# A change to a kernel

A Trainium2 kernel in raw Bass. Each change is traced through the code before it is run; then its result is given, and at the end why.

## The inputs

From the reference program:

~~~python
D_MODEL = 2048
BATCH = 1
SEQ = 512
DEPTH = 1
HEAD_DIM = 128
DN_HEADS = 6
DIL_HEADS = 4
NSA_HEADS = 6
DN_WIDTH = DN_HEADS * HEAD_DIM
DIL_WIDTH = DIL_HEADS * HEAD_DIM
NSA_WIDTH = NSA_HEADS * HEAD_DIM
MIX_WIDTH = DN_WIDTH + DIL_WIDTH + NSA_WIDTH
DN_CONV = 4
DN_CHUNK = 64
DT_MIN = 1e-3
DT_MAX = 1e-1
DIL_PATTERNS = ((128, 1), (512, 4), (2048, 16))
NSA_KV_GROUPS = 2
NSA_Q_PER_KV = NSA_HEADS // NSA_KV_GROUPS
CMP_LEN = 32
CMP_STRIDE = 16
CMP_HIDDEN = 256
SLC_BLOCK = 64
SLC_TOPK = 16
SLC_LOCAL = 2
SLC_Q_BLOCK = 32
WIN = 512
NSA_KV_COLS = 3 * 2 * NSA_KV_GROUPS * HEAD_DIM
NSA_GATE_COLS = 3 * NSA_HEADS
IN_COLS = 3 * DN_WIDTH + DN_WIDTH + 2 * DN_HEADS + 3 * DIL_WIDTH + NSA_WIDTH + NSA_KV_COLS + NSA_GATE_COLS
REL_BUCKETS = 32
REL_MAX_DIST = 2048
N_BIAS_HEADS = DIL_HEADS + NSA_HEADS
D_FF = 5632
FFN_CONV = 3
Q_BLOCK = 128
EPS = 1e-6
NEG = -1e30
kernel_name = 'hybrid_deltanet_dilated_nsa_convffn'
_drawn_inputs = setup_inputs
def setup_inputs(seed: int = 0) -> dict:
    key = jax.random.key(seed)
    ks = jax.random.split(key, 17)
    f32 = jnp.float32
    L = DEPTH
    def nrm(k, shape, scale):
        return jax.random.normal(k, shape, f32) * scale
    dt = jnp.exp(jax.random.uniform(ks[5], (L, DN_HEADS), f32, minval=math.log(DT_MIN), maxval=math.log(DT_MAX)))
    return {
        'x': nrm(ks[0], (BATCH, SEQ, D_MODEL), 1.0),
        'norm1_g': 1.0 + nrm(ks[1], (L, D_MODEL), 0.02),
        'w_in': nrm(ks[2], (L, D_MODEL, IN_COLS), D_MODEL ** -0.5),
        'dn_conv': nrm(ks[3], (L, DN_CONV, 3 * DN_WIDTH), DN_CONV ** -0.5),
        'dn_a_log': jnp.log(jax.random.uniform(ks[4], (L, DN_HEADS), f32, minval=1.0, maxval=16.0)),
        'dn_dt_bias': dt + jnp.log(-jnp.expm1(-dt)),
        'dn_norm_g': 1.0 + nrm(ks[6], (L, HEAD_DIM), 0.02),
        'cmp_pos': nrm(ks[7], (L, 2, CMP_LEN, HEAD_DIM), 0.02),
        'cmp_w1': nrm(ks[8], (L, 2, CMP_LEN * HEAD_DIM, CMP_HIDDEN), (CMP_LEN * HEAD_DIM) ** -0.5),
        'cmp_w2': nrm(ks[9], (L, 2, CMP_HIDDEN, HEAD_DIM), CMP_HIDDEN ** -0.5),
        'w_out': nrm(ks[10], (L, MIX_WIDTH, D_MODEL), MIX_WIDTH ** -0.5),
        'norm2_g': 1.0 + nrm(ks[11], (L, D_MODEL), 0.02),
        'ffn_up': nrm(ks[12], (L, D_MODEL, 2 * D_FF), D_MODEL ** -0.5),
        'ffn_conv': nrm(ks[13], (L, FFN_CONV, 2 * D_FF), FFN_CONV ** -0.5),
        'ffn_down': nrm(ks[14], (L, D_FF, D_MODEL), D_FF ** -0.5),
        'rel_bias': nrm(ks[15], (N_BIAS_HEADS, REL_BUCKETS), 0.2),
        'final_g': 1.0 + nrm(ks[16], (D_MODEL,), 0.02),
    }
def setup_inputs(seed=0):
    import zlib
    import numpy as np
    out = dict(_drawn_inputs(seed))
    spreads = {}
    factors = {'norm1_g': 4.112,
     'dn_norm_g': 7.334,
     'cmp_pos': 64.0,
     'norm2_g': 12.345,
     'final_g': 8.441,
     'rel_bias': 4.345}
    for name, (base, spread) in spreads.items():
        noise = np.random.default_rng([zlib.crc32(name.encode()), seed]).standard_normal(out[name].shape)
        drawn = base * np.exp(spread * noise) if base else spread * noise
        out[name] = jnp.asarray(drawn.astype(out[name].dtype))
    for name, factor in factors.items():
        out[name] = (out[name] * factor).astype(out[name].dtype)
    return out
~~~

## The kernel

This version passes the check below. Parts that the changes do not touch are left out, as marked.

~~~python
import math
from contextlib import ExitStack, contextmanager
from itertools import islice
import numpy as np
import concourse.bass as bass
from concourse import mybir
F32 = mybir.dt.float32
F32R = mybir.dt.float32r
ALU = mybir.AluOpType
ACT = mybir.ActivationFunctionType
AX = mybir.AxisListType
P = 128
SEQ = 512
D_MODEL = 2048
HD = 128
TB = SEQ // P
KT = D_MODEL // P
# ... lines 18 to 23 left out
GT = 4
N_GROUP = FT // GT
CMP_LEN, CMP_STRIDE, CMP_HID = 32, 16, 256
N_CMP = (SEQ - CMP_LEN) // CMP_STRIDE + 1
# ... lines 28 to 32 left out
QW = 512
# ... lines 34 to 37 left out
FFN_UNIT = 4 * DN_H + 3 * DIL_H + 6 * NSA_G + 2 * 4 + NSA_H + KT
# ... lines 39 to 50 left out
    def at(self, k=0, div=1, scale=1):
        v = scale * ((self.n + k) // div)
        return v if self.reg is None else self.reg * (scale * self.per // div) + v
# ... lines 54 to 61 left out
        for c, per, _ in counts:
# ... lines 63 to 68 left out
def program(nc, t):
    with ExitStack() as ctx:
        def sem(name):
            return ctx.enter_context(nc.semaphore(name))
# ... lines 73 to 77 left out
        w_raw = sb(ctx, "w_raw", [P, 2, 4 * QW])
# ... lines 79 to 82 left out
        eps_t = sb(ctx, "eps_t", [P, 1])
        one_t = sb(ctx, "one_t", [P, 1])
        bank = [ctx.enter_context(nc.psum_tensor(f"bank{i}", [P, QW], F32)) for i in range(8)]
        PB, W = bank[:4], bank[4:]
# ... lines 87 to 93 left out
        hi_done = sem("hi_done")
        lo_done = sem("lo_done")
        q_used = sem("q_used")
        pe_q, act_q, dve_q, sp_u = Count(), Count(), Count(), Count()
# ... lines 98 to 157 left out
        def project(pe, pb, kt, tiles=None):
# ... lines 159 to 162 left out
            hi, lo = (h_hi[:, kt, :], h_lo[:, kt, :]) if tiles is None else tiles[kt]
# ... lines 164 to 169 left out
        def filler(pe, units, before=None, first=0, done=0):
# ... lines 171 to 201 left out
        r_root, r_ok = sem("rms_root"), sem("rms_ok")
        with ExitStack() as c1, nc.Block() as block:
# ... lines 204 to 207 left out
            g1_in, const_ready, xh_hi, xh_lo, sq_a, ss_v = (
# ... lines 209 to 211 left out
            def _(sp):
                def x_piece(i):
                    a, e = X_PIECES[i]
                    sp.dma_start(xt[:, a:e, :], t["x_t"][:, a:e, :]).then_inc(x_in[i], 16)
                def first_quarter(i):
                    sp.dma_start(w_raw[:, 0, i * QW:(i + 1) * QW], t["weights"][0, :, i * QW:(i + 1) * QW])\
                        .then_inc(first_in[i], 16)
                x_piece(0)
                sp.dma_start(g1[:], t["g1"]).then_inc(g1_in, 16)
                for i in range(4):
                    first_quarter(i)
                    x_piece(i + 1)
                sp_u.n = 1
                load_unit(sp)
                sp.dma_start(sw[:], t["w_small"]).then_inc(in_small, 16)
                sp.dma_start(bl[:], t["bias_lhs"]).then_inc(bias_in, 16)
                sp.dma_start(oh[:], t["onehot"]).then_inc(bias_in, 16)
                sp.dma_start(cst[:], t["cst"]).then_inc(const_in, 16)
                sp.dma_start(ab[:], t["ab"]).then_inc(in_small, 16)
                load_unit(sp)
                load_unit(sp)
            @block.gpsimd
            def _(pool):
                nc.gpsimd.memset(eps_t[:], EPS).then_inc(const_ready, 1)
                nc.gpsimd.memset(one_t[:], 1.0).then_inc(const_ready, 1)
            @block.scalar
            def _(act):
# ... lines 239 to 262 left out
            def _(dve):
                dve.wait_ge(g1_in, 16)
                for i, (a, e) in enumerate(X_PIECES):
                    for kt in range(a, e):
                        dve.wait_ge(xh_hi, kt + 1)
                        nc.vector.scalar_tensor_tensor(h_lo[:, kt, :], xt[:, kt, :], g1[:, kt:kt + 1],
                                                       h_hi[:, kt, :].bitcast(F32), ALU.mult, ALU.subtract)\
                            .then_inc(xh_lo, 1)
                    if i < 4:
                        split_lo(dve, 1)
                split_lo(dve, 1)
                for c in range(1, 4):
                    split_lo(dve, 1)
                    dve.wait_ge(sq_a, c + 1)
                    if c > 1:
                        dve.wait_ge(ss_v, c - 1)
                    nc.vector.tensor_tensor(sq[:, 0:4, :], sq[:, 0:4, :], sq[:, 4 * c:4 * c + 4, :], ALU.add)\
                        .then_inc(ss_v, 1)
                split_lo(dve, 4)
                dve.wait_ge(r_root, 1)
                nc.vector.reciprocal(r_row[:], r_row[:]).then_inc(r_ok, 1)
            @block.tensor
            def _(pe):
                for u in range(2):
                    for kt in range(KT):
                        if u == 0:
                            pe.wait_ge(xh_lo, kt + 1)
                        project(pe, u, kt)
                pe.wait_ge(const_in, 16)
                pe.wait_ge(ss_v, 3)
                for k in range(4):
                    m = nc.tensor.matmul(W[3][:], ones, sq[:, k, :], start=(k == 0), stop=(k == 3))
                m.then_inc(ss_ps, 1)
                for kt in range(THIRD_EARLY):
                    project(pe, 2, kt)
        with ExitStack() as c2, nc.Block() as block:
# ... lines 299 to 305 left out
            ssq, rms = sb(c2, "dn_ssq", [P, TB]), sb(c2, "dn_rms", [P, TB])
# ... lines 307 to 367 left out
            def small_act(act):
# ... lines 369 to 372 left out
                astep(nc.scalar.activation(eb[:], sk[:, :, 0:DN_H].rearrange("p b h -> p h b"), ACT.Exp,
                                           scale=-1.0))
                astep(nc.scalar.activation(gate[:], sk[:, :, 2 * DN_H:].rearrange("p b c -> p c b"), ACT.Exp,
                                           scale=-1.0))
# ... lines 377 to 701 left out
            def _(sp):
                sp.dma_start(cwa[:], t["dn_conv"]).then_inc(par_in, 16)
                sp.dma_start(ng[:], t["dn_norm"]).then_inc(par_in, 16)
                load_unit(sp)
                sp.wait_ge(rev_sb, 2)
                sp.dma_start(row_d.ap()[:, :], rev[:]).then_inc(stored, 16)
                load_unit(sp)
                for i in range(0, 6, 2):
                    spread_bias(sp, range(i, i + 2))
                    load_unit(sp)
                spread_bias(sp, range(6, DIL_H + NSA_H))
                for h in range(DN_H):
                    load_units(sp, (16 + 16 * min(h + 1, DN_H - 1) + 12 * (h == DN_H - 1) + AHEAD + 3) // 4)
                    if h:
                        store_head(sp, h - 1)
                load_unit(sp)
                store_head(sp, DN_H - 1)
            @block.tensor
            def _(pe):
                fill = filler(pe, 4, first=2, done=THIRD_EARLY)
                fill(KT - THIRD_EARLY)
                small_pe(pe)
                bias_pe(pe)
                fill(4)
                rms_turn_pe(pe)
                small_turn_pe(pe)
                fill(8)
                cumulate_pe(pe)
                fill(1000)
                dn_pe(pe, 0, 4, first=True)
                with repeat(pe, DN_H - 2, (pe_q, 16, "dn_pe quarters")) as i:
                    dn_pe(pe, i + 1, 4)
                dn_pe(pe, DN_H - 1, 3, last=True)
            @block.scalar
            def _(act):
                act.wait_ge(in_small, 32)
                nc.scalar.activation(sw_hi[:], sw[:], ACT.Copy).then_inc(sm_hi, 1)
                silu_part(act, 0)
                small_act(act)
                split_hi(act, 2)
                dn_act(act, 0, 16, False)
                with repeat(act, DN_H - 2, (act_q, 16, "dn_act quarters"), (act_c, TICKS["dn_act"], "dn_act")) as i:
                    dn_act(act, i + 1, 16, False)
                dn_act(act, DN_H - 1, 12, True)
            @block.vector
            def _(dve):
                dve.wait_ge(sm_hi, 1)
                nc.vector.tensor_tensor(sw_lo[:], sw[:], sw_hi[:].bitcast(F32), ALU.subtract).then_inc(sm_lo, 1)
                dve.wait_ge(par_in, 32)
                for _ in conv_steps(dve, 0):
                    pass
                bias_dve(dve)
                small_dve(dve)
                gate_step(dve, 0)
                split_lo(dve, 2)
                nc.vector.memset(S[:], 0.0).then_inc(o_v, 1)
                dn_dve(dve, 0, 16, False, first=True)
                with repeat(dve, DN_H - 2, (dve_q, 16, "dn_dve quarters"), (dve_c, TICKS["dn_dve"], "dn_dve")) as i:
                    dn_dve(dve, i + 1, 16, False)
                dn_dve(dve, DN_H - 1, 12, True)
# ... lines 762 to 774 left out
        def attend_pe(pe, n, k, q, v, lg, PT, out, start, stop, fill, fills, after=None):
# ... lines 776 to 820 left out
        def attend_act(act, n, lg, nm, den, PT, first, split):
# ... lines 822 to 828 left out
            for b in range(TB):
                act.wait_ge(att_m, 4 * n + b + 1)
                nc.scalar.activation(lg[:, b, 0:(b + 1) * P], lg[:, b, 0:(b + 1) * P], ACT.Exp,
                                     bias=nm[:, b:b + 1], accum_out=den[:, b:b + 1]).then_inc(att_e, 1)
# ... lines 833 to 838 left out
        with ExitStack() as c3, nc.Block() as block:
# ... lines 840 to 871 left out
            def dil_dve(dve, n):
# ... lines 873 to 877 left out
                def bias(a, e):
# ... lines 879 to 888 left out
            def _(sp):
                load_table(sp, tab, range(DIL_H), TW_DIL)
                for n in range(DIL_H):
                    load_units(sp, (Q3 + 12 * (n + 1) + AHEAD + 3) // 4)
                    sp.wait_ge(ob_v, n + 1)
                    sp.dma_start(mix_d[DN_H + n, :, :], ob[0][:]).then_inc(stored, 16)
            @block.tensor
            def _(pe):
                with repeat(pe, DIL_H // 2, (pe_q, 24, "dil_pe quarters")) as i:
                    dil_pe(pe, 2 * i)
                    dil_pe(pe, 2 * i + 1)
            @block.scalar
            def _(act):
                with repeat(act, DIL_H // 2, (act_q, 24, "dil_act quarters")) as i:
                    dil_act(act, 2 * i)
                    dil_act(act, 2 * i + 1)
            @block.vector
            def _(dve):
                take_qk(dve, 0)
                for n in range(DIL_H):
                    dil_dve(dve, n)
# ... lines 910 to 941 left out
        with ExitStack() as c4, nc.Block() as block:
# ... lines 943 to 1054 left out
            def nsa_act(act, r, last):
# ... lines 1056 to 1070 left out
                def exps(t):
                    b = t % TB
                    act.wait_ge(att_m, 4 * n0 + t + 1)
                    nc.scalar.activation(lg[:, b, 0:(b + 1) * P], lg[:, b, 0:(b + 1) * P], ACT.Exp,
                                         bias=nm[:, b:b + 1], accum_out=den[:, b:b + 1]).then_inc(att_e, 1)
# ... lines 1076 to 1101 left out
            def take_q(dve, r):
                for g in range(NSA_G):
                    dve.wait_ge(q_used, Q_HEAD + 8 * r - 4 * (1 - g))
                    nc.vector.scalar_tensor_tensor(qs[g][:], PB[g][:], SCALE, r_row[:], ALU.mult, ALU.mult).then_inc(q_ev, 1)
# ... lines 1106 to 1109 left out
            def nsa_dve(dve, r, last):
# ... lines 1111 to 1115 left out
                def bias_of(g):
                    hd = NSA_R * g + r
                    def bias(a, e, s=1):
# ... lines 1119 to 1167 left out
                for g in range(NSA_G):
                    dve.wait_ge(att_o, N4 + 4 * r + 2 * g + 2)
                    nc.vector.tensor_copy(ob[g][:], PB[2 + g][:]).then_inc(o_v4, 1)
                dve.wait_ge(o_v4, 2 * r + 2)
            @block.sync
            def _(sp):
# ... lines 1174 to 1179 left out
                sp.wait_ge(q_used, Q_HEAD - 4)
                load_table(sp, tab, range(DIL_H, DIL_H + NSA_H), TW_NSA)
                for r in range(NSA_R):
                    load_units(sp, (Q_HEAD + 8 * min(r + 1, NSA_R - 1) + AHEAD + 3) // 4 + (r == NSA_R - 1))
                    if r == NSA_R - 1:
                        sp.wait_ge(q_used, Q_HEAD + 8 * r)
# ... lines 1186 to 1196 left out
            def _(pe):
# ... lines 1198 to 1204 left out
                def mlp_quarter(i, q):
                    s = pe_q.n % RING
                    pe.wait_ge(lo_done, pe_q.at(1))
# ... lines 1208 to 1213 left out
                    m.then_inc(q_used, 1)
# ... lines 1215 to 1263 left out
            def _(act):
                split_hi(act, 4)
                for n, (kind, u) in enumerate(KV_ORDER):
                    if kind == "unit" and u in V_UNITS:
                        act.wait_ge(q_used, unit_end(u))
                        if u in V_UNITS[2:]:
                            act.wait_ge(kv_tr, V_UNITS.index(u) - 1)
                        nc.scalar.activation(KV_DST[u], PB[u % 4][:], ACT.Copy).then_inc(v_ev, 1)
                    if kind == "mlp" and u % MLP == MLP - 1:
                        act.wait_ge(q_used, Q4 + 4 * (n + 1))
# ... lines 1274 to 1280 left out
                    if kind == "unit" and u in BLOCKS_AT:
                        i = BLOCKS_AT.index(u)
                        act.wait_ge(cb_v, i + 1)
                        nc.scalar.activation(cb_hi[i], cb, ACT.Copy).then_inc(cb_a, 1)
# ... lines 1285 to 1289 left out
            def _(dve):
# ... lines 1291 to 1295 left out
                def blocks(i):
                    for g in range(NSA_G):
                        for a in range(2):
                            src = lg[:, 2 * i + g, CMP_STRIDE * a:CMP_STRIDE * (a + N_CMP)]\
                                .rearrange("p (c l) -> p c l", l=CMP_STRIDE)
                            dst = cb[:, CMP_STRIDE * a:CMP_STRIDE * (a + 1), g * N_CMP:(g + 1) * N_CMP]\
# ... lines 1302 to 1308 left out
                def blocks_lo(i):
                    dve.wait_ge(cb_a, i + 1)
                    nc.vector.tensor_tensor(cb_lo[i], cb, cb_hi[i].bitcast(F32), ALU.subtract).then_inc(cb_l, 1)
                    dve.wait_ge(cb_l, i + 1)
                def take_unit(u):
                    dve.wait_ge(q_used, unit_end(u))
                    nc.vector.tensor_tensor(KV_DST[u], PB[u % 4][:], r_row[:], ALU.mult).then_inc(kx_ev, 1)
# ... lines 1316 to 1353 left out
        CG = D_MODEL // QW
        HALF = SEQ // 2
        FAR, FARQ = 4, 4 * FFN_UNIT
        STEPQ, N_STEP = 18, CG * (N_GROUP - 1)
        c5 = ctx.enter_context(ExitStack())
        x1 = sb(c5, "x1_t", [P, KT, SEQ])
        f_hi, f_lo = sb(c5, "w_hi_far", [P, FAR, QW], F32R), sb(c5, "w_lo_far", [P, FAR, QW], F32R)
# ... lines 1361 to 1363 left out
        g2, fg = sb(c5, "n2_g", [P, KT]), sb(c5, "fin_g", [P, KT])
        fwg = sb(c5, "ffn_wg", [P, 2, 6 * GT])
        p5, ones_f = sb(c5, "ffn_p5", [P, HALF]), sb(c5, "ffn_ones", [P, P])
# ... lines 1367 to 1381 left out
        ssq, sq = ob
        xr_in, g2_in, wo_free, h2_a, h2_v, sq_a, ss_v = (
            sem(n) for n in ("xr_in", "n2_g_in", "wo_free", "h2_a", "h2_v", "x1_sq", "x1_ss"))
        Q5 = Q_HEAD + 8 * (NSA_R - 1)
        def far_hi(act, src):
            if act_q.n >= FARQ + FAR:
                act.wait_ge(q_used, act_q.at(1 - FAR))
            nc.scalar.activation(f_hi[:, act_q.n % FAR, :], src, ACT.Copy).then_inc(hi_done, 1)
            act_q.n += 1
        def far_lo(dve, src):
            dve.wait_ge(hi_done, dve_q.at(1))
            s = dve_q.n % FAR
            nc.vector.tensor_tensor(f_lo[:, s, :], src, f_hi[:, s, :].bitcast(F32), ALU.subtract).then_inc(lo_done, 1)
            dve_q.n += 1
        def unit_hi(act, n=1):
            for _ in range(n):
                act.wait_ge(raw_in[(act_q.n // 4) % 2], act_q.at(8, div=8, scale=16))
# ... lines 1399 to 1402 left out
        def h2_high(act, d):
            nc.scalar.activation(h2(d, 0), pair3(x1[:, d, :]), ACT.Copy, scale=g2[:, d:d + 1]).then_inc(h2_a, 1)
        def h2_low(dve, d):
            dve.wait_ge(h2_a, d + 1)
            nc.vector.scalar_tensor_tensor(h2(d, 1), pair3(x1[:, d, :]), g2[:, d:d + 1], h2(d, 0).bitcast(F32),
                                           ALU.mult, ALU.subtract).then_inc(h2_v, 1)
        def square(act, d):
            act.wait_ge(ss_v, d + 1)
            nc.scalar.activation(sq[:], x1[:, d, :], ACT.Square).then_inc(sq_a, 1)
        def add_square(dve, d):
            dve.wait_ge(sq_a, d + 1)
            dve.wait_ge(ss_v, d + 1)
            nc.vector.tensor_tensor(ssq[:], ssq[:], sq[:], ALU.add).then_inc(ss_v, 1)
        def residual(dve, d):
            dve.wait_ge(q_used, Q5 + (4 * (d + 1) if d > 1 else 10 + d))
            nc.vector.tensor_tensor(x1[:, d, :], x1[:, d, :], PB[d % 4][:], ALU.add).then_inc(wo_free, 1)
            dve.wait_ge(wo_free, 4 + d + 1)
        with nc.Block() as block:
            @block.sync
            def _(sp):
                for c in range(CG):
                    sp.dma_start(x1[:, 4 * c:4 * c + 4, :], t["x_t"][:, 4 * c:4 * c + 4, :]).then_inc(xr_in, 16)
                sp.dma_start(g2[:], t["g2"]).then_inc(g2_in, 16)
                sp.dma_start(fg[:], t["final_g"]).then_inc(g2_in, 16)
                sp.dma_start(fwg[:], t["ffn_conv"][:, 0:2, :]).then_inc(g2_in, 16)
                load_units(sp, FFN_UNIT)
                load_unit(sp)
            @block.tensor
            def _(pe):
                for u, kt in WO_FRONT[len(WO_EARLY):]:
                    pe.wait_ge(m_lo, len(MIX_EARLY) if kt < MIX_LATE[0] else KT)
                    project(pe, u, kt, MIX)
                for d in range(3, KT):
                    pe.wait_ge(wo_free, d + 1)
                    for kt in range(KT):
                        project(pe, d % 4, kt, MIX)
            @block.scalar
            def _(act):
                for i in range(len(MIX_EARLY), KT):
                    mix_hi(act, i)
                for d in range(KT):
                    if d < KT - 2:
                        split_hi(act, 4 if d != 1 else 0)
                    elif d == KT - 2:
                        unit_hi(act, FAR)
                    if d < KT - 1:
                        act.wait_ge(wo_free, 4 + d + 1)
                        square(act, d)
                act.wait_ge(g2_in, 48)
                act.wait_ge(lo_done, FARQ)
                for d in range(H2A):
                    h2_high(act, d)
            @block.vector
            def _(dve):
                dve.sem_inc(wo_free, 4)
                for i in range(len(MIX_EARLY), KT):
                    mix_lo(dve, i)
                dve.wait_ge(m_lo, KT)
                nc.vector.memset(ssq[:], 0.0).then_inc(ss_v, 1)
                for d in range(KT):
                    if d < KT - 2:
                        split_lo(dve, 4 if d != 1 else 0)
                    elif d == KT - 2:
                        unit_lo(dve, FAR)
                    if d == 0:
                        dve.wait_ge(xr_in, 64)
                    if d < KT - 1:
                        residual(dve, d)
                        add_square(dve, d)
                dve.wait_ge(g2_in, 48)
                for d in range(H2A):
                    h2_low(dve, d)
        Q7 = Q5 + 16 * CG
        assert Q7 == FARQ
        QS = Q7 + 8 * GT
        QF = QS + STEPQ * N_STEP
        class Step:
            def __init__(self, k):
                self.k = k
            def at(self, mult, off):
                return mult * self.k + off
            def group(self):
                return self.k // CG + 1
# ... lines 1486 to 1493 left out
        LAST = (piece(BX11, 0), piece(BX11, 1), piece(BX12, 0), piece(BX12, 1),
# ... lines 1495 to 1497 left out
        with ExitStack() as c7, nc.Block() as block:
# ... lines 1499 to 1501 left out
            UG1_LOW, UV1_LOW, UV0_LOW = flat[:, 1:6:4, :], flat[:, 3:6:2, :], flat[:, 2:5:2, :]
            us = (ug, uv)
            r2 = r_row
            (sc_v, conv_v7, tap_a, silu7, prod_v, gh_a, gl_v, dn_free, dn_ps, taps_in, s_v, cp_a, c_v, t_hi, t_lo) = (
                sem(f"ffn_{n}") for n in ("scaled conv tap silu prod g_hi g_lo down_free down_ps taps_in "
                                          "sums copied corner t_hi t_lo").split())
# ... lines 1508 to 1518 stand in the diff
                        pe.wait_ge(wo_free, 4 + KT - 4 + u + 1)
                    else:
                        pe.wait_ge(sc_v, u - 3)
                    for kt in range(KT):
                        s = pe_q.n % FAR
                        if u == 0:
                            pe.wait_ge(h2_v, kt + 1)
                        if kt % 4 == 0:
                            pe.wait_ge(lo_done, pe_q.at(1))
                        k = slice(kt % 4 * P, (kt % 4 + 1) * P)
                        for n, (w, part) in enumerate(((f_hi, 0), (f_lo, 0), (f_hi, 1))):
                            m = nc.tensor.matmul(pair3(PB[u % 4][:]), w[:, s, k], h2(kt, part),
                                                 start=(kt == 0 and n == 0), stop=(kt == KT - 1 and n == 2))
                        if kt % 4 == 3:
                            m.then_inc(q_used, 1)
                            pe_q.n += 1
                    if u == 0:
                        pe.wait_ge(ss_v, KT + 1)
                        nc.tensor.matmul(W[0][:], ones_f[:], ssq[:], start=True, stop=True).then_inc(rms_ps, 1)
            def product_pe(pe, bank, moving, wide, fresh, done):
                both, main = bank[:], bank[:, 0:HALF]
                for half in range(2):
                    s = pe_q.n % FAR
                    pe.wait_ge(lo_done, pe_q.at(1))
                    for kt in range(4):
                        w_h, w_l = (w[:, s, kt * P:(kt + 1) * P] for w in (f_hi, f_lo))
# ... lines 1545 to 1553 left out
                    m.then_inc(q_used, 1)
                    pe_q.n += 1
            def down_quarter_pe(pe, st, group, kt):
                s = pe_q.n % FAR
                pe.wait_ge(lo_done, pe_q.at(1))
                if st.k % CG == 0:
                    pe.wait_ge(gl_v, st.at(1, kt + 1))
                x = g_tile(group, kt)
                for b in range(4):
                    if kt == 0:
                        pe.wait_ge(dn_free, st.at(4, b + 1))
                    for n, (w, part) in enumerate(((f_hi, 0), (f_lo, 0), (f_hi, 1))):
                        m = nc.tensor.matmul(W[b][:], w[:, s, b * P:(b + 1) * P], x[:, part, :],
# ... lines 1567 to 1597 stand in the diff
                pe.wait_ge(cp_a, st.at(5, 1))
                product_pe(pe, A, Y11, False, True, False)
                pe.wait_ge(c_v, st.at(3, 1))
                product_pe(pe, Bk, Y21, True, True, True)
                down_quarter_pe(pe, st, down, 0)
                pe.wait_ge(cp_a, st.at(5, 7))
                product_pe(pe, A, T2, True, False, False)
# ... lines 1605 to 1616 left out
            def tap_of(group, v, k, j):
                n = (v * 3 + k) * GT + j
                return fwg[:, group % 2, n:n + 1]
            def tap(act, v, group, j):
                nc.scalar.activation((cg, cv)[v], us[v], ACT.Copy, scale=tap_of(group, v, 2, j)).then_inc(tap_a, 1)
            def step_hi(act, st, j):
# ... lines 1623 to 1644 left out
                elif n == 16:
                    act.wait_ge(in_x22, st.at(16, IN0 + one))
                far_hi(act, SOURCES[n])
            LAST_READY = {4: (in_x21, 1), 6: (in_x22, 1), 8: (in_da, 1), 9: (in_db, 1), 10: (in_x11, 2), 12: (in_x12, 2),
                          14: (in_x21, 2)}
            def last_hi(act, n):
                if n in LAST_READY:
# ... lines 1652 to 1658 stand in the diff
                nc.scalar.activation(dst, src, ACT.Copy).then_inc(cp_a, 1)
            def step_act(act, st):
                A, C = PB[st.k % 2], PB[3]
                up, j = st.k // CG + 1, st.k % CG
                pup, pj = (up, j - 1) if j else (up - 1, GT - 1)
                def q(n):
                    return st.at(STEPQ, QS + n)
                step_hi(act, st, 4)
                step_hi(act, st, 5)
                act.wait_ge(q_used, q(2))
                copy_out(act, ug[:, 0:HALF], A[:, 0:HALF])
# ... lines 1670 to 1674 left out
                act.wait_ge(q_used, q(7))
# ... lines 1676 to 1678 left out
                act.wait_ge(q_used, q(9))
                act.wait_ge(c_v, st.at(3, 3))
                copy_out(act, p5[:], C[:, 0:HALF])
                act.wait_ge(prod_v, st.at(1, 4))
                nc.scalar.activation(g_tile(pup, pj)[:, 0, :], cg, ACT.Copy).then_inc(gh_a, 1)
# ... lines 1684 to 1688 left out
                act.wait_ge(gl_v, st.at(1, 4))
# ... lines 1690 to 1692 left out
                act.wait_ge(q_used, q(15))
# ... lines 1694 to 1699 left out
                act.wait_ge(q_used, q(18))
                copy_out(act, UV0_LOW, halves(A))
            def step_lo(dve, j):
                far_lo(dve, SOURCES[j % STEPQ])
            def scale_up(dve, v):
                nc.vector.tensor_tensor(us[v], us[v], r2[:], ALU.mult).then_inc(sc_v, 1)
            def conv_up(dve, v, done, group, j):
                dst, u = (cg, cv)[v], us[v]
                dve.wait_ge(sc_v, done)
                dve.wait_ge(tap_a, done)
                link(dve, nc.vector.scalar_tensor_tensor(dst[:, 1:SEQ], u[:, 0:SEQ - 1], tap_of(group, v, 1, j),
                                                         dst[:, 1:SEQ], ALU.mult, ALU.add))
                nc.vector.scalar_tensor_tensor(dst[:, 2:SEQ], u[:, 0:SEQ - 2], tap_of(group, v, 0, j),
                                               dst[:, 2:SEQ], ALU.mult, ALU.add).then_inc(conv_v7, 1)
# ... lines 1714 to 1717 left out
            def gate_lo(dve, n, group, j):
# ... lines 1719 to 1721 left out
                nc.vector.tensor_tensor(x[:, 1, :], cg, x[:, 0, :].bitcast(F32), ALU.subtract).then_inc(gl_v, 1)
            def down_add(dve, st, b):
                d = 4 * (st.k % CG) + b
                dve.wait_ge(q_used, st.at(STEPQ, QS + 16))
                dve.wait_ge(dn_free, st.at(4, 4 + b))
                nc.vector.tensor_tensor(x1[:, d, :], x1[:, d, :], W[b][:], ALU.add).then_inc(dn_free, 1)
            def first_sum(dve, st):
                dve.wait_ge(in_x21, st.at(16, IN0 + 16))
                dve.wait_ge(in_x22, st.at(16, IN0 + 16))
                nc.vector.tensor_tensor(BX21, BX21, BX22, ALU.add).then_inc(s_v, 1)
            def second_sum(dve, st):
                dve.wait_ge(s_v, st.at(4, 1))
                dve.wait_ge(in_x11, st.at(16, IN0 + 16))
                dve.wait_ge(lo_done, st.at(STEPQ, QS + 2))
                nc.vector.tensor_tensor(BX11, BX21, BX11, ALU.subtract).then_inc(s_v, 1)
            def fourth_sum(dve, st):
                dve.wait_ge(s_v, st.at(4, 2))
                dve.wait_ge(lo_done, st.at(STEPQ, QS + 4))
                nc.vector.tensor_tensor(BX12, BX12, BX11, ALU.subtract).then_inc(s_v, 1)
            def third_sum(dve, st):
                dve.wait_ge(lo_done, st.at(STEPQ, QS + 9))
                nc.vector.tensor_tensor(BX21, BX22, BX11, ALU.subtract).then_inc(s_v, 1)
            def added(dve, dst, src):
                link(dve, nc.vector.tensor_tensor(dst, dst, src, ALU.add))
            def corner(dve, dst, src):
                nc.vector.tensor_tensor(dst, dst, src, ALU.add).then_inc(c_v, 1)
            def step_dve(dve, st, nxt, before=True):
# ... lines 1749 to 1751 left out
                def add(b):
# ... lines 1753 to 1776 left out
                dve.wait_ge(q_used, st.at(STEPQ, QS + 4))
# ... lines 1778 to 1789 left out
                dve.wait_ge(q_used, st.at(STEPQ, QS + 12))
# ... lines 1791 to 1817 left out
            def t_high(act, T, a, src):
                nc.scalar.activation(y[:, T[a], :, 0, :], src, ACT.Copy).then_inc(t_hi, 1)
            def t_low(dve, T, a, src):
                dve.wait_ge(t_hi, 2 * T_ORDER[T] + a + 1)
                nc.vector.tensor_tensor(y[:, T[a], :, 1, :], src, y[:, T[a], :, 0, :].bitcast(F32), ALU.subtract).then_inc(t_lo, 1)
# ... lines 1823 to 1825 left out
            def t1_raw(dve, k):
                dve.wait_ge(h2_a, KT + k + 1)
                t_raw(dve, k, HALF, t1f[:, k // 4, k % 4, 1, :], t2f[:, k // 4, k % 4, 0, :])
            def t2_raw(dve, k):
                dve.wait_ge(h2_v, KT + k + 1)
                t_raw(dve, 8 + k, HALF, t2f[:, k // 4, k % 4, 1, :], t1f[:, k // 4, k % 4, 1, :])
# ... lines 1832 to 1834 left out
            def t3_raw(dve, k):
                dve.wait_ge(h2_a, KT + 8 + k + 1)
                t_raw(dve, 8 + k, HALF, t3f[:, k // 4, k % 4, :], t3f[:, k // 4, k % 4, :])
            @block.sync
            def _(sp):
                load_units(sp, FFN_UNIT + 2 * GT)
                src = t["ffn"]
                def load(dst, row, a, n, signal):
                    s = src[row, :, a * QW:(a + n) * QW] if isinstance(row, int) else \
                        src[bass.ds(row, 1), :, a * QW:(a + n) * QW].rearrange("u p n -> p (u n)")
                    sp.dma_start(dst, s).then_inc(signal, 16)
                load(piece(BD, 0), 0, 8, 1, in_da)
                load(piece(BD, 1), 0, 9, 1, in_db)
                sp.wait_ge(lo_done, QS - 4)
                load(BX11, 0, 0, 2, in_x11)
                load(BX12, 0, 2, 2, in_x12)
                sp.wait_ge(lo_done, QS)
                load(BX21, 0, 4, 2, in_x21)
                load(BX22, 0, 6, 2, in_x22)
                for s in range(N_STEP):
                    def split(n):
                        sp.wait_ge(lo_done, s * STEPQ + (QS + n))
                    split(5)
# ... lines 1858 to 1860 left out
                    if s % CG == 1 and s // CG + 2 < N_GROUP:
                        group = s // CG + 2
                        sp.wait_ge(conv_v7, 8 * (group - 1))
                        sp.dma_start(fwg[:, group % 2, :], t["ffn_conv"][:, group, :]).then_inc(taps_in, 16)
                    split(10)
                    load(piece(BD, 1), s, 11, 1, in_db)
                    split(12)
                    load(BX12, s + 1, 2, 2, in_x12)
                    split(13)
                    load(piece(BD, 0), s + 1, 8, 1, in_da)
                    split(15)
                    load(BX21, s + 1, 4, 2, in_x21)
                    split(16)
                    load(piece(BD, 1), s + 1, 9, 1, in_db)
                    split(18)
                    load(BX22, s + 1, 6, 2, in_x22)
                sp.wait_ge(lo_done, QF + 2)
                load(BX11, N_STEP, 10, 2, in_x11)
                sp.wait_ge(lo_done, QF + 4)
# ... lines 1880 to 1888 stand in the diff
                first_up_pe(pe)
# ... lines 1890 to 1904 stand in the diff
                    .then_inc(h2_a, 1)
            def t3_first(act, k):
                nc.scalar.activation(t3f[:, k // 4, k % 4, :], x1[:, k, HALF:], ACT.Copy, scale=g2[:, k:k + 1])\
                    .then_inc(h2_a, 1)
            def between_act(act, j, half, n):
                if (j, half) == (0, 1):
                    t1_first(act, 2 * n)
# ... lines 1912 to 1940 left out
            @block.scalar
            def _(act):
# ... lines 1943 to 1946 left out
                for j in range(GT):
# ... lines 1948 to 1950 left out
                    if j == 0:
                        act.wait_ge(rms_ps, 1)
                        nc.scalar.activation(r2[:], W[0][:], ACT.Sqrt, bias=eps_t[:], scale=1.0 / D_MODEL).then_inc(rms_root, 1)
                    else:
                        act.wait_ge(gl_v, j)
                    act.wait_ge(sc_v, 2 * j + 1)
                    tap(act, 0, 0, j)
                    for n in range(4):
                        if j < GT - 1:
# ... lines 1960 to 1965 left out
                    if j < GT - 1:
# ... lines 1967 to 1969 left out
                        nc.scalar.activation(g_tile(0, j)[:, 0, :], cg, ACT.Copy).then_inc(gh_a, 1)
                act.wait_ge(q_used, QS)
                act.wait_ge(cp_a, 5)
                copy_out(act, uv, PB[3][:])
                act.wait_ge(h2_v, KT + 32)
                for a in range(2):
                    t_high(act, T3, a, t3f[:, a])
# ... lines 1977 to 2008 stand in the diff
                for d in range(H2A, KT):
                    h2_low(dve, d)
                add_square(dve, KT - 1)
                for j in range(GT):
                    for n in range(4):
                        unit_lo(dve, 1)
                        between_dve(dve, j, 0, n)
                    if j == 0:
                        dve.wait_ge(rms_root, 1)
                        nc.vector.reciprocal(r2[:], r2[:]).then_inc(rms_ok, 1)
                        dve.wait_ge(rms_ok, 1)
                    dve.wait_ge(q_used, Q7 + 8 * j + 4)
                    nc.vector.tensor_tensor(ug, PB[2 * (j % 2)][:], r2[:], ALU.mult).then_inc(sc_v, 1)
                    conv_up(dve, 0, 2 * j + 1, 0, j)
                    if j < GT - 1:
# ... lines 2024 to 2026 left out
                        dve.wait_ge(q_used, Q7 + 8 * j + 8)
                        nc.vector.tensor_tensor(uv, PB[2 * (j % 2) + 1][:], r2[:], ALU.mult).then_inc(sc_v, 1)
# ... lines 2029 to 2039 left out
                dve.wait_ge(cp_a, 6)
                dve.sem_inc(c_v, 2)
                for k in range(N_STEP):
                    step_dve(dve, Step(k), Step(k + 1) if k < N_STEP - 1 else None, k > 0)
                st = Step(N_STEP)
                dve.wait_ge(cp_a, st.at(5, 6))
# ... lines 2046 to 2079 stand in the diff
    nf = np.maximum(n, 1).astype(np.float32)
    large = exact + (np.log(nf / np.float32(exact)) / np.float32(math.log(REL_MAX / exact))
                     * np.float32(BUCKETS - exact)).astype(np.int32)
    return np.where(n < exact, n, np.minimum(large, BUCKETS - 1))
def constant_tiles():
    i, j = np.arange(P)[:, None], np.arange(P)[None, :]
    def level(b):
# ... lines 2087 to 2094 left out
    for n, b in enumerate(LEVELS):
# ... lines 2096 to 2106 left out
def stream(w_in, cmp_w1, w_out, ffn_up, ffn_down):
# ... lines 2108 to 2116 left out
    for h in range(DN_H):
        for part in range(4):
            columns(w_in, part * dn_w + h * HD)
    for h in range(DIL_H):
        for part in range(3):
            columns(w_in, dil0 + part * dil_w + h * HD)
# ... lines 2123 to 2131 left out
    for u, part in enumerate(parts):
# ... lines 2133 to 2204 left out
~~~

## The check

Each version is built for the chip and then run in the instruction-level simulator with its race detector on. The run must end, and the outputs must be finite and agree with the reference within bounds. A version can fail by a data race, a semaphore race, a deadlock, NaN or inf, wrong values, a read of memory that it has not written, or a refusal by the build. The simulator fills memory that was never written with NaN and refuses most reads of bytes that still belong to an earlier tile. The race detector takes semaphore waits and drains, with what follows from them, as order. Queue order serves between TensorE's matmuls and transposes, except in the row-tile case below; on another engine it does not order a compute instruction's write after an earlier compute instruction's read, whatever the distance. It also counts as data races, when nothing orders them, two engines on one PSUM bank and 32-partition quadrant, reads included; two matmuls from different row tiles of one tiling mode into one bank and quadrant; and two Pool instructions in which different Q7 cores both read or both write the same 16 partitions, the cores being counted from each operand's start partition. A wait on an engine's compute instruction covers its earlier compute instructions. Most reads of SBUF or PSUM bytes last written under another tensor's name are refused, padding included.

## Change 1, to the kernel above

~~~diff
--- before.py
+++ after.py
@@ -1508,11 +1508,23 @@
             in_x11, in_x12, in_x21, in_x22, in_da, in_db = block_in
             IN0 = 16
             SQ_SUMMED, SQ_SLOTS = KT - 4, 8
-            OUT_PIECES = (*((d, d + 2) for d in range(0, KT - 2, 2)), (KT - 2, KT - 1), (KT - 1, KT))
-            def fin_square(d):
+            FIN_N = 2 * KT
+            OUT_PIECES = (*((0, d, d + 4) for d in range(0, KT, 4)), *((1, d, d + 2) for d in range(0, KT - 2, 2)),
+                          (1, KT - 2, KT - 1), (1, KT - 1, KT))
+            COLS = (slice(0, HALF), slice(HALF, SEQ))
+            FIRST_HALF = (*((c, kt) for c in range(2) for kt in range(GT - 1)), (0, GT - 1), (1, GT - 1),
+                          *((c, kt) for c in range(2, CG) for kt in range(GT)))
+            LAST_DONE = (*(FIRST_HALF.index((c, GT - 1)) + 1 for c in range(CG)), *(16 + GT * (c + 1) for c in range(CG)))
+            def fin_square(h, d):
                 k = d % SQ_SLOTS
-                return w_raw[:, k // 4, k % 4 * SEQ:(k % 4 + 1) * SEQ]
-            rms_ps, rms_root, rms_ok, fin_v, out_s = (sem(f"rms_{n}") for n in "sum_ps root2 ok2 scaled out".split())
+                return w_raw[:, k // 4, k % 4 * SEQ + h * HALF:k % 4 * SEQ + (h + 1) * HALF]
+            rms_ps, rms_root, rms_ok, fin_v, ss_p, out_s = (
+                sem(f"rms_{n}") for n in "sum_ps root2 ok2 scaled sum_p out".split())
+            def last_weights(q):
+                if q < FAR:
+                    return f_hi[:, (QF + q) % FAR, :], f_lo[:, (QF + q) % FAR, :]
+                a, k = (q - FAR) // 2, 2 * ((q - FAR) % 2)
+                return tuple(y[:, a, k + part].rearrange("p h n -> p (h n)") for part in range(2))
             def first_up_pe(pe):
                 for u in range(2 * GT):
                     if u < 4:
@@ -1567,31 +1579,34 @@
                                              start=(kt == 0 and n == 0), stop=(kt == GT - 1 and n == 2))
                 m.then_inc(q_used, 1)
                 pe_q.n += 1
-            def last_bank(c, b):
-                return PB[(0, 2, 3, 1)[b]] if c % 2 == 0 else W[b]
-            def last_quarter_pe(pe, c, kt):
-                s = pe_q.n % FAR
-                pe.wait_ge(lo_done, pe_q.at(1))
-                if c == 0:
-                    pe.wait_ge(gl_v, N_STEP + kt + 1)
+            def last_bank(n, b):
+                return (PB[(0, 2, 3, 1)[b]] if n % 2 == 0 else W[b])[:, 0:HALF]
+            def last_quarter_pe(pe, h, c, kt):
+                n, q = CG * h + c, GT * c + kt
+                if h == 0:
+                    pe.wait_ge(lo_done, QF + q + 1)
+                    if c == 0:
+                        pe.wait_ge(gl_v, N_STEP + kt + 1)
+                hi, lo = last_weights(q)
                 x = g_tile(N_GROUP - 1, kt)
                 for b in range(4):
                     if kt == 0:
-                        if c:
-                            pe.wait_ge(dn_free, 4 * N_STEP + 4 * (c - 1) + b + 1)
+                        if n:
+                            pe.wait_ge(dn_free, 4 * N_STEP + 4 * (n - 1) + b + 1)
+                            if (n, b) == (CG + 2, 0):
+                                pe.wait_ge(rms_root, 2)
                         elif b == 0:
                             pe.wait_ge(cp_a, 6 + 5 * (N_STEP - 1))
                         elif b < 3:
                             pe.wait_ge(c_v, 3 * N_STEP + b)
                         else:
                             pe.wait_ge(cp_a, 6 + 5 * N_STEP)
-                    for n, (w, part) in enumerate(((f_hi, 0), (f_lo, 0), (f_hi, 1))):
-                        m = nc.tensor.matmul(last_bank(c, b)[:], w[:, s, b * P:(b + 1) * P], x[:, part, :],
-                                             start=(kt == 0 and n == 0), stop=(kt == GT - 1 and n == 2))
+                    for i, (w, part) in enumerate(((hi, 0), (lo, 0), (hi, 1))):
+                        m = nc.tensor.matmul(last_bank(n, b), w[:, b * P:(b + 1) * P], x[:, part, COLS[h]],
+                                             start=(kt == 0 and i == 0), stop=(kt == GT - 1 and i == 2))
                     if kt == GT - 1 and b < 3:
                         m.then_inc(dn_ps, 1)
                 m.then_inc(q_used, 1)
-                pe_q.n += 1
             def step_pe(pe, st):
                 A, Bk, C = PB[st.k % 2], PB[2], PB[3]
                 down = st.k // CG
@@ -1652,7 +1667,13 @@
                     signal, times = LAST_READY[n]
                     per_step = 2 if signal in (in_da, in_db) else 1
                     act.wait_ge(signal, IN0 + 16 * (per_step * N_STEP + times))
-                far_hi(act, LAST[n])
+                if n == FAR:
+                    act.wait_ge(q_used, QF - 2)
+                nc.scalar.activation(last_weights(n)[0], LAST[n], ACT.Copy).then_inc(hi_done, 1)
+            def last_lo(dve, n):
+                dve.wait_ge(hi_done, QF + n + 1)
+                hi, lo = last_weights(n)
+                nc.vector.tensor_tensor(lo, LAST[n], hi.bitcast(F32), ALU.subtract).then_inc(lo_done, 1)
             def halves(bank):
                 return bank[:].rearrange("p (h n) -> p h n", h=2)
             def copy_out(act, dst, src):
@@ -1880,9 +1901,9 @@
                 load(BX12, N_STEP + 1, 0, 2, in_x12)
                 sp.wait_ge(lo_done, QF + 6)
                 load(BX21, N_STEP + 1, 2, 2, in_x21)
-                for a, e in OUT_PIECES:
-                    sp.wait_ge(fin_v, e)
-                    sp.dma_start(t["out"][:, a:e, :], x1[:, a:e, :]).then_inc(out_s, 16)
+                for h, a, e in OUT_PIECES:
+                    sp.wait_ge(fin_v, KT * h + e)
+                    sp.dma_start(t["out"][:, a:e, COLS[h]], x1[:, a:e, COLS[h]]).then_inc(out_s, 16)
                 sp.wait_ge(out_s, 16 * len(OUT_PIECES))
             @block.tensor
             def _(pe):
@@ -1890,15 +1911,23 @@
                 pe.wait_ge(t_lo, 6)
                 for k in range(N_STEP):
                     step_pe(pe, Step(k))
+                for c, kt in FIRST_HALF:
+                    last_quarter_pe(pe, 0, c, kt)
+                root = PB[0][:, HALF:]
                 for c in range(CG):
                     for kt in range(GT):
+                        if (c, kt) == (1, 2):
+                            pe.wait_ge(ss_p, KT)
+                            pe.wait_ge(dn_free, 4 + 4 * N_STEP + 4 * CG + 1)
+                            nc.tensor.matmul(root, ones_f[:], ssq[:, COLS[0]], start=True, stop=True).then_inc(rms_ps, 1)
                         if (c, kt) == (CG - 1, GT - 1):
-                            pe.wait_ge(ss_v, KT + 1 + SQ_SUMMED)
-                            nc.tensor.matmul(PB[0][:], ones_f[:], ssq[:], start=True, stop=False)
-                        last_quarter_pe(pe, c, kt)
+                            pe.wait_ge(ss_p, KT + SQ_SUMMED)
+                            pe.wait_ge(dn_free, 4 + 4 * N_STEP + 4 * (CG + 2) + 1)
+                            nc.tensor.matmul(root, ones_f[:], ssq[:, COLS[1]], start=True, stop=False)
+                        last_quarter_pe(pe, 1, c, kt)
                 for d in range(SQ_SUMMED, KT):
-                    pe.wait_ge(sq_a, KT + d + 1)
-                    m = nc.tensor.matmul(PB[0][:], ones_f[:], fin_square(d), start=False, stop=(d == KT - 1))
+                    pe.wait_ge(sq_a, 2 * KT + d + 1)
+                    m = nc.tensor.matmul(root, ones_f[:], fin_square(1, d), start=False, stop=(d == KT - 1))
                 m.then_inc(rms_ps, 1)
             def t1_first(act, k):
                 nc.scalar.activation(t2f[:, k // 4, k % 4, 0, :], x1[:, k, 0:HALF], ACT.Copy, scale=g2[:, k:k + 1])\
@@ -1977,32 +2006,61 @@
                 for k in range(N_STEP):
                     step_act(act, Step(k))
                 st = Step(N_STEP)
+                last_hi(act, 4)
+                last_hi(act, 5)
                 act.wait_ge(sc_v, st.at(2, 8))
                 tap(act, 1, N_GROUP - 1, GT - 1)
-                last_hi(act, 4)
+                last_hi(act, 6)
+                last_hi(act, 7)
                 act.wait_ge(prod_v, st.at(1, 4))
                 nc.scalar.activation(g_tile(N_GROUP - 1, GT - 1)[:, 0, :], cg, ACT.Copy).then_inc(gh_a, 1)
-                for n in range(5, 8):
+                for n in range(8, 16):
                     last_hi(act, n)
-                for d in range(KT):
-                    if d % 4 == 0 and 0 < d < KT - 4:
-                        for n in range(d + 4, d + 8):
-                            last_hi(act, n)
-                    act.wait_ge(dn_free, 4 + 4 * N_STEP + d + 1)
+                def root(h):
+                    act.wait_ge(rms_ps, 2 + h)
+                    nc.scalar.activation(r2[:, COLS[h]], PB[0][:, HALF:], ACT.Sqrt, bias=eps_t[:], scale=1.0 / D_MODEL)\
+                        .then_inc(rms_root, 1)
+                for i in range(FIN_N):
+                    h, d = i // KT, i % KT
+                    if i == KT + 4:
+                        root(0)
+                    act.wait_ge(dn_free, 4 + 4 * N_STEP + i + 1)
                     if d >= SQ_SLOTS:
-                        act.wait_ge(ss_v, KT + 1 + d - SQ_SLOTS + 1)
-                    nc.scalar.activation(fin_square(d), x1[:, d, :], ACT.Square).then_inc(sq_a, 1)
-                act.wait_ge(rms_ps, 2)
-                nc.scalar.activation(r2[:], PB[0][:], ACT.Sqrt, bias=eps_t[:], scale=1.0 / D_MODEL).then_inc(rms_root, 1)
-            def square_sum(dve, d):
-                dve.wait_ge(sq_a, KT + d + 1)
-                if d:
-                    dve.wait_ge(ss_v, KT + 1 + d)
-                    nc.vector.tensor_tensor(ssq[:], ssq[:], fin_square(d), ALU.add).then_inc(ss_v, 1)
-                else:
-                    nc.vector.tensor_copy(ssq[:], fin_square(d)).then_inc(ss_v, 1)
+                        act.wait_ge(ss_p, i - SQ_SLOTS + 1)
+                    nc.scalar.activation(fin_square(h, d), x1[:, d, COLS[h]], ACT.Square).then_inc(sq_a, 1)
+                root(1)
+            @block.gpsimd
+            def _(pool):
+                pool.wait_ge(gl_v, N_STEP + GT)
+                for i in range(KT + SQ_SUMMED):
+                    h, d = i // KT, i % KT
+                    if d == 0:
+                        continue
+                    dst = ssq[:, COLS[h]]
+                    pool.wait_ge(sq_a, KT + i + 1)
+                    if d > 1:
+                        pool.wait_ge(ss_p, i)
+                    other = fin_square(h, 0) if d == 1 else dst
+                    nc.gpsimd.tensor_tensor(dst, other, fin_square(h, d), ALU.add).then_inc(ss_p, 2 if d == 1 else 1)
             @block.vector
             def _(dve):
+                def last_add(dve, h, c):
+                    n = CG * h + c
+                    for b in range(4):
+                        if b < 3:
+                            dve.wait_ge(dn_ps, 3 * n + b + 1)
+                        else:
+                            dve.wait_ge(q_used, QF + LAST_DONE[n])
+                        dve.wait_ge(dn_free, 4 + 4 * N_STEP + 4 * n + b)
+                        dst = x1[:, 4 * c + b, COLS[h]]
+                        nc.vector.tensor_tensor(dst, dst, last_bank(n, b), ALU.add).then_inc(dn_free, 1)
+                def recip(dve, h):
+                    dve.wait_ge(rms_root, 2 + h)
+                    nc.vector.reciprocal(r2[:, COLS[h]], r2[:, COLS[h]]).then_inc(rms_ok, 1)
+                    dve.wait_ge(rms_ok, 2 + h)
+                def scale(dve, h, d):
+                    x = x1[:, d, COLS[h]]
+                    nc.vector.scalar_tensor_tensor(x, x, fg[:, d:d + 1], r2[:, COLS[h]], ALU.mult, ALU.mult).then_inc(fin_v, 1)
                 dve.sem_inc(dn_free, 4)
                 link(dve, nc.vector.memset(ones_f[:], 1.0))
                 residual(dve, KT - 1)
@@ -2046,34 +2104,31 @@
                 dve.wait_ge(c_v, st.at(3, 3))
                 added(dve, uv, low)
                 scale_up(dve, 1)
+                last_lo(dve, 4)
                 conv_up(dve, 1, st.at(2, 8), N_GROUP - 1, GT - 1)
                 product_gate(dve, st.at(1, 4))
-                far_lo(dve, LAST[4])
+                last_lo(dve, 5)
                 gate_lo(dve, st.at(1, 4), N_GROUP - 1, GT - 1)
-                for n in range(5, 8):
-                    far_lo(dve, LAST[n])
-                for c in range(CG):
-                    if 0 < c < CG - 1:
-                        for n in range(4):
-                            far_lo(dve, LAST[4 * c + 4 + n])
-                    for b in range(4):
-                        if b < 3:
-                            dve.wait_ge(dn_ps, 3 * c + b + 1)
-                        else:
-                            dve.wait_ge(q_used, QF + 4 * (c + 1))
-                        dve.wait_ge(dn_free, 4 + 4 * N_STEP + 4 * c + b)
-                        dst = x1[:, 4 * c + b, :]
-                        nc.vector.tensor_tensor(dst, dst, last_bank(c, b)[:], ALU.add).then_inc(dn_free, 1)
-                        if 0 < 4 * c + b < SQ_SUMMED:
-                            square_sum(dve, 4 * c + b - 1)
-                    if c == CG - 2:
-                        square_sum(dve, SQ_SUMMED - 1)
-                dve.wait_ge(rms_root, 2)
-                nc.vector.reciprocal(r2[:], r2[:]).then_inc(rms_ok, 1)
-                dve.wait_ge(rms_ok, 2)
+                for n in range(6, 10):
+                    last_lo(dve, n)
+                last_add(dve, 0, 0)
+                last_lo(dve, 10)
+                last_lo(dve, 11)
+                last_add(dve, 0, 1)
+                for n in range(12, 16):
+                    last_lo(dve, n)
+                last_add(dve, 0, 2)
+                last_add(dve, 0, 3)
+                last_add(dve, 1, 0)
+                recip(dve, 0)
+                last_add(dve, 1, 1)
+                for c in range(2, CG):
+                    for d in range(8 * (c - 2), 8 * (c - 1)):
+                        scale(dve, 0, d)
+                    last_add(dve, 1, c)
+                recip(dve, 1)
                 for d in range(KT):
-                    nc.vector.scalar_tensor_tensor(x1[:, d, :], x1[:, d, :], fg[:, d:d + 1], r2[:], ALU.mult, ALU.mult)\
-                        .then_inc(fin_v, 1)
+                    scale(dve, 1, d)
 def rel_bucket(dist):
     exact = BUCKETS // 2
     n = np.maximum(dist, 0)
~~~

### Trace

1. Hunks in order.
- Helpers: `OUT_PIECES` gains a column half, and `FIRST_HALF`, `LAST_DONE`, `COLS`, `ss_p` and `last_weights` are new. `fin_square(h, d)` takes half slots of `w_raw`.
- `last_bank`/`last_quarter_pe`: the output is 256 columns wide, over 8 passes n = 4h + c. They touch PB, W, `dn_free`, `dn_ps`, `q_used`, `lo_done`.
- `last_hi`/`last_lo`: quarters 4 to 15 go to `y`.
- SP: stores are per half.
- PE tail: `FIRST_HALF`, then the second half, with two root sums in `PB[0][:, HALF:]`.
- ACT tail: all highs come early, then 32 half squares and two roots.
- Pool: new sums in `ssq`.
- DVE tail: `last_add`, `recip`, `scale`.

2. Weight slots. For q < 4, `f_hi[:, (QF + q) % FAR, :]` is the slot that `act_q.n % FAR` gives for quarter QF+q. The old tail started at `LAST[4]`, so four quarters are already made when the loop ends. `last_lo(4)` waits `hi_done` QF+5 and raises `lo_done` to QF+5; PE's q=4 waits QF+5. q=15 uses QF+16 on both sides.

3. Is `y` free when q=4 overwrites it? q=4 maps to a=0, k=0; q=5 to a=0, k=2; q=15 to a=5, k=2. From `y[:, T[a], :, 0, :]` the axes after a are kt, part and column, so `y[:, a, k + part]` is [P, 2, 256], flattened to 512. k+part is at most 3, and a product uses kt up to 3. The declaration is left out; `t_lo` 6 shows three T blocks of two indices each, so indices 0 to 5 are plausible. The guard `QF - 2` looks short of the last product (quarters 17 and 18). However, `step_act` ends with `act.wait_ge(q_used, q(18))`, which for the last step is QF, and `last_hi(act, 4)` follows the loop. All product reads of `y` are therefore complete. DVE's low part waits `hi_done` and inherits this.

4. Do the squares destroy `LAST` sources in `w_raw`? DVE runs `last_lo(10)` only after `last_add(0,0)`, while ACT's first square may write `w_raw[:,0,0:256]` once the first add is done. The placement of BX and BD is left out. The old tail bounds it. Squares 0 to 3 filled all of `w_raw[:,0]` before ACT read `LAST[8..11]`. Squares 4 to 7 filled `w_raw[:,1]` before ACT read `LAST[12..15]`. The old version ran race-free with right values, so 8 to 11 are outside the first half of `w_raw`, and 12 to 15 are outside all of it. If 10 or 11 were in `w_raw[:,1]`, the new squares 4 to 7 wait for the adds of n=1, which follow `last_lo(10)` and `last_lo(11)`. Lows 4 to 9 precede the first add. ACT's own earlier reads are covered through `hi_done`, the DVE low and `dn_free`. Closed.

5. Order among loads and highs. SP needs `lo_done` QF+6 for the last BX21 load, which is `last_lo(5)`. That needs `last_hi(5)`, now before the tap. `conv_up` needs the tap, after `last_hi(5)`; `last_lo(4)` needs only `last_hi(4)`. `last_hi(14)` waits for that load, and nothing before `last_lo(5)` depends on it. No cycle.

6. PE passes. `FIRST_HALF` is (0,0),(0,1),(0,2),(1,0),(1,1),(1,2),(0,3),(1,3), then c=2 and c=3. n=0 accumulates in PB and n=1 in W, so the interleaved groups share no bank. `LAST_DONE` = 7, 8, 12, 16, 20, 24, 28, 32, each the `q_used` count after that pass's kt=3. `dn_ps` rises in pass order: n=1 ends at 6, as `3 * n + b + 1` needs. Activation tile 3 is waited for at (0,3), before (1,3).

7. Bank reuse. Pass n waits `dn_free` 4N+4(n-1)+b+1; the add of n-2, bank b, gives 4+4N+4(n-2)+b+1, the same number. For n=1 it is the last `down_add` of W[b], value 4N+b+1. For n=7 it is the add of n=5. No DVE read meets a PE write.

8. First root. During n=5 (W banks), PE waits `ss_p` 16 and `dn_free` 4+4N+17, the add of n=4 from PB[0]. Its `start=True` clears the bank's bits, as the Trainium skill's PSUM page says, but no group is open in PB[0] and the left half has been consumed. ACT reads the right half after `rms_ps` 2. n=6 rewrites PB[0] only after `rms_root` 2, raised by that read.

9. Second root. It starts before the last quarter of n=7, after `dn_free` 4+4N+25, the PB[0] add of n=6. The intervening quarter writes W. The four matmuls with `start=False` then add to the bits just set over the same 256 columns. They wait `sq_a` 32+d+1, and square i=16+d raises `sq_a` to 16+i+1, which is equal. `rms_ps` becomes 3, what `root(1)` awaits.

10. Pool counts. i=1 reads two squares and raises `ss_p` to 2; i=2 waits 2; i=15 gives 16. i=16 is skipped; i=17 starts the other half of `ssq` and gives 18; i=27 gives 28, PE's second wait. ACT reuse: i=8 waits 1, i=10 waits 3 (Pool i=2), i=24 waits 17 (Pool i=17), i=28 waits 21 (Pool i=20, which read slot 4). Squares of h=1, d<8 need no reuse wait, since they land in untouched columns. Pool accumulates through SBUF with a wait each time, and fp32 SBUF operands are legal for it. The early PE read of `ssq` reaches Pool through `rms_ps` 1, ACT and `sq_a`.

11. Circular waits in the tail? `root(0)` sits before square 20 and needs only squares 0 to 15. DVE's `recip(0)` follows `last_add(1,0)`, which feeds squares 16 to 19 ahead of `root(0)`. PE then starts n=6, and DVE scales 0 to 7 before it adds n=6. PE's wait for `ss_p` 28 needs squares to 27, fed by n=6, whose b=3 waits QF+28, already issued. No cycle.

12. `x1` and `r2`. `scale(0, d)` overwrites what ACT squared; `rms_root` 2 comes from an ACT instruction after all h=0 squares. `root(1)` writes only the right half of `r2`, and DVE's h=0 scaling reads only the left. h=1 scaling waits `rms_root` 3, after every square. DVE's earlier h=0 adds are complete through the `dn_free` chain.

13. Stores. `fin_v` 16h+e matches the scaling order: h=0 d=0..7, then 8..15, then h=1. Pieces cover 0 to 16 in both halves. No SBUF tensor is added, only one semaphore.

14. The counts close on both sides. The riskiest new access is the weights written into `y`, closed by `act.wait_ge(q_used, q(18))`. What remains is the unseen extent of `y` and the placement of the BX tiles, where the printed lines point to safety. A pass is expected.

Verdict before the run: it passes the check (chance of passing: 87 in 100).

### Result

The version passed the check. It also gave the right result on a Trainium2 chip.

## Why change 1 passed

A near version failed with a data race:

~~~text
PsumBankConflict: PSUM bank conflict (core 0): PE WRITE(bank0) and the earlier DVE READ(bank0) both use PSUM bank 0, partitions 0-31, and nothing orders them: the earlier instruction is DVE instruction #2936 and engine PE is only synchronized with DVE instructions through #2935.
Prior Instruction I-25627 : DVE TensorTensor wait:S[ffn_down_free]>=180 out=[dt.float32@x1_t_set+256:[[8192, 128], [1, 256]]] in=[dt.float32@x1_t_set+256:[[8192, 128], [1, 256]], dt.float32@bank0_set:[[512, 128], [1, 256]]] op=AluOpType.add  update:S[ffn_down_free]++1
[cut]
~~~

From that version to this one:

~~~diff
--- before.py
+++ after.py
@@ -1594,4 +1594,6 @@
                         if n:
                             pe.wait_ge(dn_free, 4 * N_STEP + 4 * (n - 1) + b + 1)
+                            if (n, b) == (CG + 2, 0):
+                                pe.wait_ge(rms_root, 2)
                         elif b == 0:
                             pe.wait_ge(cp_a, 6 + 5 * (N_STEP - 1))
@@ -1917,8 +1919,9 @@
                         if (c, kt) == (1, 2):
                             pe.wait_ge(ss_p, KT)
+                            pe.wait_ge(dn_free, 4 + 4 * N_STEP + 4 * CG + 1)
                             nc.tensor.matmul(root, ones_f[:], ssq[:, COLS[0]], start=True, stop=True).then_inc(rms_ps, 1)
                         if (c, kt) == (CG - 1, GT - 1):
                             pe.wait_ge(ss_p, KT + SQ_SUMMED)
-                            pe.wait_ge(rms_root, 2)
+                            pe.wait_ge(dn_free, 4 + 4 * N_STEP + 4 * (CG + 2) + 1)
                             nc.tensor.matmul(root, ones_f[:], ssq[:, COLS[1]], start=True, stop=False)
                         last_quarter_pe(pe, 1, c, kt)
~~~

The weakest spot is the root sum sharing bank0 with the pass outputs: `root = PB[0][:, HALF:]`.

The message's DVE add waits `ffn_down_free` >= 180. With N_STEP = 40, 4 + 160 + 4n + b = 180 gives n = 4, b = 0, and `x1_t_set+256` is d = 0 in the second column half. It reads bank0's left half. Pass 5 makes PE wait only up to 160 + 16 + 3 + 1 = 180, the last add of pass 3. `ss_p` 16 covers squares fed by passes 0 to 3 only. That matches "through #2935". The PE write is likely the first root matmul, before (1, 2). The added `dn_free` wait is 4 + 160 + 16 + 1 = 181, that very add.

Disjoint columns do not help: the rule, in the check, the message and the Trainium skill's PSUM page, goes by bank and quadrant.

Two further waits differ. `pe.wait_ge(rms_root, 2)` now stands before pass 6 writes bank0, so ACT's read in `root(0)` is finished; the near version had it only before pass 7's last quarter. That second race is not run. The second root's `dn_free` wait, 189, is already implied: `ss_p` 28 needs square 27, which waits 192.

The trace in hindsight. The forecast was right. Step 8 decided it: it ties the first root to `dn_free` 4+4N+17 = 181, the pass 4 add from `PB[0]`, and pass 6 to `rms_root` 2. These are the two places where the near version lacked order. Step 9's 189 is right too. Step 14 names the weights in `y` as riskiest, though the near run failed at bank0. Step 3 rested on the left-out declaration of `y`, and step 4 inferred the placement of the BX and BD tiles from the old order. The pass settles both doubts for the simulator, and the chip's right result agrees.

To carry over. When a new matmul puts a side sum into the unused columns of a PSUM bank still being evacuated, check that PE waits for every other engine's read of that bank and quadrant, in both directions: before the side sum is written, and before the bank's next pass overlaps the side sum's reader.
